# WKV scan, first stage: triangular block evacuated to a contiguous double-buffered tile, with the ScalarE progress counts and its VectorE and TensorE readers

A Trainium2 kernel in raw Bass, reviewed for correctness before it was run.

## The reference

~~~python
import jax, jax.numpy as jnp
from jax import lax
import numpy as np
D_MODEL = 1024
BATCH = 1
SEQ = 1024
DEPTH = 2
GRID_W = 64
CTX_LEN = 256
N_MIXERS = 2
D_INNER = D_MODEL
HEAD_DIM = 64
N_HEADS = D_INNER // HEAD_DIM
N_FGROUPS = 8
FGROUP_DIM = D_INNER // N_FGROUPS
LORA_DECAY = 64
LORA_ICLR = 64
LORA_VRES = 32
N_DIR = 2
N_TSHIFT = 6
N_FOURIER = (DEPTH + 1) // 2
N_RWKV = DEPTH // 2
RMS_EPS = 1e-6
GN_EPS = 64e-5
kernel_name = "fnet_rwkv7_sandwich_adaln_prefix_trunk"
def rmsnorm(x, g):
    x32 = x.astype(jnp.float32)
    y = x32 * lax.rsqrt(jnp.mean(x32 * x32, axis=-1, keepdims=True) + RMS_EPS)
    return (y * g.astype(jnp.float32)).astype(x.dtype)
def modulation(cond, w, b):
    return jnp.split(jax.nn.silu(cond) @ w + b, 3, axis=-1)
def shift_grid(h):
    b_, t, d = h.shape
    g = h.reshape(b_, t // GRID_W, GRID_W, d)
    p = jnp.pad(g, ((0, 0), (1, 1), (1, 1), (0, 0)))
    nb = (p[:, :-2, 1:-1] + p[:, 2:, 1:-1] + p[:, 1:-1, :-2] + p[:, 1:-1, 2:]) * 0.25
    return nb.reshape(b_, t, d)
def shift_seq(h):
    p = jnp.pad(h, ((0, 0), (1, 1), (0, 0)))
    return (p[:, :-2] + p[:, 2:]) * 0.5
def fourier_mixer(h, w_in, w_mix, b_mix, w_out):
    b_, t, _ = h.shape
    u, z = jnp.split(h @ w_in, 2, axis=-1)
    ug = u.reshape(b_, t, N_FGROUPS, FGROUP_DIM).astype(jnp.float32)
    f = jnp.fft.fftn(ug, axes=(1, 3), norm="ortho").real.astype(h.dtype)
    f = jnp.einsum('btgc,gce->btge', f, w_mix).reshape(b_, t, D_INNER) + b_mix
    return (f * jax.nn.silu(z)) @ w_out
def rwkv_features(h, shift_fn, mu, w_in, w0, w1, w2, a0, a1, a2, k_k, k_a, v_res):
    heads = lambda t: t.reshape(t.shape[:-1] + (N_HEADS, HEAD_DIM))
    xs = h[None] + (shift_fn(h) - h)[None] * mu[:, None, None, :]
    r, k, v, gz = jnp.einsum('pbtd,pde->pbte', xs[:4], w_in)
    xv, xw, xa = xs[2], xs[4], xs[5]
    if v_res is not None:
        v_first, v0, v1, v2 = v_res
        v = v + (v_first - v) * jax.nn.sigmoid(v0 + (xv @ v1) @ v2)
    kk = heads(k * k_k).astype(jnp.float32)
    kk = kk / jnp.maximum(jnp.linalg.norm(kk, axis=-1, keepdims=True), 1e-12)
    wz = w0[:, None, None, :] + jnp.einsum('nbtl,nle->nbte', jnp.tanh(jnp.einsum('btd,ndl->nbtl', xw, w1)), w2)
    decay = jnp.exp(-jnp.exp(-jax.nn.softplus(-wz.astype(jnp.float32)) - 0.5))
    a = jax.nn.sigmoid(a0[:, None, None, :] + jnp.einsum('nbtl,nle->nbte', jnp.einsum('btd,ndl->nbtl', xa, a1), a2))
    k_dir = k[None] * (1 + (a - 1) * k_a)
    b = kk[None] * heads(a)
    return heads(r), heads(k_dir), heads(v), kk, heads(decay), b, gz, v
def wkv_scan(state, r, w, k, v, a, b, reverse):
    def step(s, inp):
        r_t, w_t, k_t, v_t, a_t, b_t = inp
        sa = jnp.einsum('bhij,bhj->bhi', s, a_t)
        s = s * w_t[:, :, None, :] + sa[..., None] * b_t[:, :, None, :] + v_t[..., None] * k_t[:, :, None, :]
        return s, jnp.einsum('bhij,bhj->bhi', s, r_t)
    tm = lambda t: jnp.swapaxes(t, 0, 1).astype(jnp.float32)
    state, y = lax.scan(step, state, tuple(tm(t) for t in (r, w, k, v, a, b)), reverse=reverse)
    return state, jnp.swapaxes(y, 0, 1)
def run_scan(state, feats, n, reverse):
    r, k_dir, v, kk, decay, b = feats[:6]
    return wkv_scan(state, r, decay[n], k_dir[n], v, -kk, b[n], reverse)
def rwkv_output(y, feats, r_k, ln_w, ln_b, w_out):
    r, k_dir, v, gz = feats[0], feats[1], feats[2], feats[6]
    b_, t = y.shape[:2]
    mean = jnp.mean(y, axis=-1, keepdims=True)
    var = jnp.mean(jnp.square(y - mean), axis=-1, keepdims=True)
    yn = ((y - mean) * lax.rsqrt(var + GN_EPS)).reshape(b_, t, D_INNER).astype(gz.dtype) * ln_w + ln_b
    bonus = jnp.sum(jnp.sum(r[None] * k_dir * r_k, axis=-1, keepdims=True), axis=0) * v
    return ((yn + bonus.reshape(b_, t, D_INNER)) * jax.nn.silu(gz)) @ w_out
def rwkv_mixer(h_ctx, h_lat, mu, w_in, w0, w1, w2, a0, a1, a2, k_k, k_a, r_k, ln_w, ln_b, w_out,
               v_res_ctx, v_res_lat, ctx_out):
    fc = rwkv_features(h_ctx, shift_seq, mu, w_in, w0, w1, w2, a0, a1, a2, k_k, k_a, v_res_ctx)
    fl = rwkv_features(h_lat, shift_grid, mu, w_in, w0, w1, w2, a0, a1, a2, k_k, k_a, v_res_lat)
    state0 = jnp.zeros((h_lat.shape[0], N_HEADS, HEAD_DIM, HEAD_DIM), jnp.float32)
    y_ctx = 0.0
    y_lat = 0.0
    for n, rev in enumerate((False, True)):
        s_ctx, yc = run_scan(state0, fc, n, rev)
        _, yl = run_scan(s_ctx, fl, n, rev)
        y_ctx = y_ctx + yc
        y_lat = y_lat + yl
    out_lat = rwkv_output(y_lat, fl, r_k, ln_w, ln_b, w_out)
    out_ctx = rwkv_output(y_ctx, fc, r_k, ln_w, ln_b, w_out) if ctx_out else None
    return out_ctx, out_lat, fc[7], fl[7]
def setup_inputs(seed: int = 0) -> dict:
    key = jax.random.key(seed)
    ks = iter(jax.random.split(key, 40))
    nrm = lambda shape, s: jax.random.normal(next(ks), shape, jnp.float32) * s
    nv = max(N_RWKV - 1, 0)
    return {
        "x": nrm((BATCH, SEQ, D_MODEL), 1.0),
        "c": nrm((BATCH, D_MODEL), 1.0),
        "ctx": nrm((BATCH, CTX_LEN, D_MODEL), 1.0),
        "c_ctx": nrm((D_MODEL,), 1.0),
        "mod_w": nrm((DEPTH, D_MODEL, 3 * D_MODEL), D_MODEL ** -0.5),
        "mod_b": nrm((DEPTH, 3 * D_MODEL), 0.02),
        "norm_pre": 1.0 + nrm((DEPTH, D_MODEL), 0.05),
        "norm_post": 1.0 + nrm((DEPTH, D_MODEL), 0.05),
        "f_w_in": nrm((N_FOURIER, D_MODEL, 2 * D_INNER), D_MODEL ** -0.5),
        "f_w_mix": nrm((N_FOURIER, N_FGROUPS, FGROUP_DIM, FGROUP_DIM), FGROUP_DIM ** -0.5),
        "f_b_mix": nrm((N_FOURIER, D_INNER), 0.02),
        "f_w_out": nrm((N_FOURIER, D_INNER, D_MODEL), D_INNER ** -0.5),
        "r_mu": jax.random.uniform(next(ks), (N_RWKV, N_TSHIFT, D_MODEL), jnp.float32),
        "r_w_in": nrm((N_RWKV, 4, D_MODEL, D_INNER), D_MODEL ** -0.5),
        "r_w0": jax.random.uniform(next(ks), (N_RWKV, N_DIR, D_INNER), jnp.float32, minval=-3.0, maxval=0.5),
        "r_w1": nrm((N_RWKV, N_DIR, D_MODEL, LORA_DECAY), D_MODEL ** -0.5),
        "r_w2": nrm((N_RWKV, N_DIR, LORA_DECAY, D_INNER), 0.5 * LORA_DECAY ** -0.5),
        "r_a0": nrm((N_RWKV, N_DIR, D_INNER), 0.5),
        "r_a1": nrm((N_RWKV, N_DIR, D_MODEL, LORA_ICLR), D_MODEL ** -0.5),
        "r_a2": nrm((N_RWKV, N_DIR, LORA_ICLR, D_INNER), LORA_ICLR ** -0.5),
        "r_v0": nrm((nv, D_INNER), 0.5),
        "r_v1": nrm((nv, D_MODEL, LORA_VRES), D_MODEL ** -0.5),
        "r_v2": nrm((nv, LORA_VRES, D_INNER), LORA_VRES ** -0.5),
        "r_k_k": 1.0 + nrm((N_RWKV, D_INNER), 0.1),
        "r_k_a": 1.0 + nrm((N_RWKV, D_INNER), 0.1),
        "r_r_k": nrm((N_RWKV, N_HEADS, HEAD_DIM), 0.1),
        "r_ln_w": 1.0 + nrm((N_RWKV, D_INNER), 0.05),
        "r_ln_b": nrm((N_RWKV, D_INNER), 0.01),
        "r_w_out": nrm((N_RWKV, D_INNER, D_MODEL), D_INNER ** -0.5),
    }
def reference(x, c, ctx, c_ctx, mod_w, mod_b, norm_pre, norm_post, f_w_in, f_w_mix, f_b_mix, f_w_out,
              r_mu, r_w_in, r_w0, r_w1, r_w2, r_a0, r_a1, r_a2, r_v0, r_v1, r_v2,
              r_k_k, r_k_a, r_r_k, r_ln_w, r_ln_b, r_w_out):
    cond_lat = c[:, None, :]
    cond_ctx = c_ctx[None, None, :]
    v_first_ctx = None
    v_first_lat = None
    for i in range(DEPTH):
        last = i == DEPTH - 1
        kind = i % N_MIXERS
        j = i // N_MIXERS
        need_ctx = (not last) or kind == 1
        sh, sc, gt = modulation(cond_lat, mod_w[i], mod_b[i])
        h_lat = rmsnorm(x, norm_pre[i]) * (1 + sc) + sh
        if need_ctx:
            sh_c, sc_c, gt_c = modulation(cond_ctx, mod_w[i], mod_b[i])
            h_ctx = rmsnorm(ctx, norm_pre[i]) * (1 + sc_c) + sh_c
        if kind == 0:
            o_lat = fourier_mixer(h_lat, f_w_in[j], f_w_mix[j], f_b_mix[j], f_w_out[j])
            o_ctx = None if last else fourier_mixer(h_ctx, f_w_in[j], f_w_mix[j], f_b_mix[j], f_w_out[j])
        else:
            if j == 0:
                vres_c = None
                vres_l = None
            else:
                vres_c = (v_first_ctx, r_v0[j - 1], r_v1[j - 1], r_v2[j - 1])
                vres_l = (v_first_lat, r_v0[j - 1], r_v1[j - 1], r_v2[j - 1])
            o_ctx, o_lat, v_c, v_l = rwkv_mixer(
                h_ctx, h_lat, r_mu[j], r_w_in[j], r_w0[j], r_w1[j], r_w2[j], r_a0[j], r_a1[j], r_a2[j],
                r_k_k[j], r_k_a[j], r_r_k[j], r_ln_w[j], r_ln_b[j], r_w_out[j], vres_c, vres_l, not last)
            if j == 0:
                v_first_ctx = v_c
                v_first_lat = v_l
        x = x + gt * rmsnorm(o_lat, norm_post[i])
        if not last:
            ctx = ctx + gt_c * rmsnorm(o_ctx, norm_post[i])
    return x
_drawn_inputs = setup_inputs
def setup_inputs(seed=0):
    import zlib
    import numpy as np
    out = dict(_drawn_inputs(seed))
    spreads = {}
    factors = {'f_b_mix': 3.676, 'r_ln_w': 2.852, 'r_ln_b': 40.768}
    for name, (base, spread) in spreads.items():
        noise = np.random.default_rng([zlib.crc32(name.encode()), seed]).standard_normal(out[name].shape)
        drawn = base * np.exp(spread * noise) if base else spread * noise
        out[name] = __import__('jax').numpy.asarray(drawn.astype(out[name].dtype))
    for name, factor in factors.items():
        out[name] = (out[name] * factor).astype(out[name].dtype)
    return out
~~~

## The kernel before

This version passed the check below.

Parts that the change does not touch are left out, as marked.

~~~python
from contextlib import ExitStack
import numpy as np
import concourse.bass as bass
from concourse import mybir
F32 = mybir.dt.float32
I32 = mybir.dt.int32
AX = mybir.AxisListType.X
ALU = mybir.AluOpType
ACT = mybir.ActivationFunctionType
P = 128
D = 1024
KT = D // P
CTX = 256
LAT = 1024
T = CTX + LAT
HD = 64
LORA = 64
NDIR = 2
CH = 128
NCH = T // CH
FG = P
HALF = LAT // 2
BLK = [(0, 512), (512, 512), (1024, 256)]
RMS_EPS = 1e-6
GN_EPS = 64e-5
DECAY = float(np.exp(-0.5))
VEC = {}
# ... lines 28 to 32 left out
NVEC = sum(v[1] for v in VEC.values())
FEATS = ("kd0", "b0", "sw0", "negkk", "kd1", "b1", "sw1", "r")
NF = len(FEATS)
def lat(a):
    return slice(CTX + a, CTX + LAT)
def build(nc, A):
    es = ExitStack()
    with es:
        held = []
        def sem(name):
            held.append(nc.alloc_semaphore(name=name))
# ... lines 44 to 49 left out
        def dram(name, shape):
            return nc.dram_tensor(name, shape, F32, kind="Internal").ap()
# ... lines 52 to 61 left out
        ps = es.enter_context(nc.psum_tensor("ps", [P, 8, 512], F32))
        vec = es.enter_context(nc.sbuf_tensor("vec", [P, NVEC], F32))
        mod = es.enter_context(nc.sbuf_tensor("mod", [P, 2, 24, 2], F32))
        pre_s = es.enter_context(nc.sbuf_tensor("pre_s", [P, 2, KT, 2], F32))
        post_s = es.enter_context(nc.sbuf_tensor("post_s", [P, 2, KT, 2], F32))
        ones = es.enter_context(nc.sbuf_tensor("ones", [P, P], F32))
        hones = es.enter_context(nc.sbuf_tensor("hones", [P, P], F32))
        ident = es.enter_context(nc.sbuf_tensor("ident", [P, P], F32))
        eps = es.enter_context(nc.sbuf_tensor("eps", [P, 4], F32))
        kam = es.enter_context(nc.sbuf_tensor("kam", [P, KT], F32))
        nkk = es.enter_context(nc.sbuf_tensor("nkk", [P, KT], F32))
        cond = es.enter_context(nc.sbuf_tensor("cond", [P, KT, 2], F32))
        sig = es.enter_context(nc.sbuf_tensor("cond_sig", [P, 2 * KT], F32))
# ... lines 75 to 98 left out
        xt = l0.enter_context(nc.sbuf_tensor("xt", [P, KT, T], F32))
        fgo = l0.enter_context(nc.sbuf_tensor("fgo", [P, KT, T], F32))
        h0 = l0.enter_context(nc.sbuf_tensor("h0", [P, KT, T], F32))
        flat_go = fgo[:].rearrange("p k t -> p (k t)")
        flat_h0 = h0[:].rearrange("p k t -> p (k t)")
        NT = T // P
# ... lines 105 to 108 left out
        with ExitStack() as ph:
            def sb(name, shape):
                return ph.enter_context(nc.sbuf_tensor(name, shape, F32))
# ... lines 112 to 133 left out
            BZ, BX, BY, BCU, BCZ = 0, 1, 2, 7, 5
            PARTS = (1, 2, 5, 6, 3, 7, 4)
            part_done = lambda g, i: g * 7 + PARTS.index(i) + 1
            KEPT, SUMS = {"p1": 1, "p5": 2, "u2": 3}, {"11": 1, "12": 2, "22": 3}
# ... lines 138 to 144 left out
            NM = 3
# ... lines 146 to 160 left out
            AFFINE = ((1, slice(0, CTX)), (0, slice(CTX, CTX + HALF)), (0, slice(CTX + HALF, T)))
            with nc.Block() as block:
# ... lines 163 to 229 left out
                def _(act):
# ... lines 231 to 241 left out
                    for g in range(KT):
                        act.wait_ge(cwp, g + 1)
                        act.activation(cw[:, g, :], ps[:, 6 - g % 2 * 4, 0:256], ACT.Copy).then_inc(cwr, 1)
                    act.wait_ge(mod_done, 6)
                    act.wait_ge(xn_ready, KT)
# ... lines 247 to 249 left out
                    def keep(g, name, i, bank):
                        act.wait_ge(p_mm, part_done(g, i))
                        act.activation(part[name][:], ps[:, bank, :], ACT.Copy).then_inc(p_kept, 1)
                    for g in range(KT):
                        if g:
# ... lines 255 to 267 left out
                        act.wait_ge(c_mm, g * 2 + (1 if g else 2))
                        act.activation(ub[:, 0:CTX], ps[:, BCU, 0:CTX], ACT.Copy).then_inc(u_out, 1)
                        act.wait_ge(p_mm, part_done(g, 4))
                        act.activation(zsig[:, CTX:CTX + HALF], ps[:, BX, :], ACT.Sigmoid).then_inc(zs_out, 1)
                        act.wait_ge(ab_mm, g * 3 + 3)
                        act.activation(ab[:, 8:10, :], ps[:, 0, 0:2 * P].rearrange("p (c e) -> p c e", c=2), ACT.Copy).then_inc(abx_out, 1)
                        act.activation(am[:], ps[0:1, 0, 2 * P:4 * P], ACT.Copy).then_inc(abx_out, 1)
                        act.wait_ge(c_mm, g * 2 + 2)
                        act.activation(zsig[:, 0:CTX], ps[:, BCZ, 0:CTX], ACT.Sigmoid).then_inc(zs_out, 1)
                        act.wait_ge(f_mm, g * 5 + 1)
                        act.activation(qs[:, 0:QUART + 1], ps[:, 6, 0:QUART + 1], ACT.Copy).then_inc(q_out, 1)
                        act.wait_ge(f_mm, g * 5 + 2)
                        act.activation(qs[:, QUART + 1:2 * QUART + 1], ps[:, 7, 0:QUART], ACT.Copy).then_inc(q_out, 1)
                @block.vector
                def _(v):
# ... lines 283 to 331 left out
                    for g in range(KT):
# ... lines 333 to 366 left out
                        L = CTX + HALF
# ... lines 368 to 492 left out
        h1 = l0.enter_context(nc.sbuf_tensor("h1", [P, KT, T], F32))
        fo = l0.enter_context(nc.sbuf_tensor("k_feats", [P, 3, NDIR, T], F32))
# ... lines 495 to 497 left out
        GW = 64
        with ExitStack() as ph:
            def sb(name, shape):
                return ph.enter_context(nc.sbuf_tensor(name, shape, F32))
            slab = [spare[:, s * 3 * D:(s + 1) * 3 * D] for s in range(2)]
            ORDER = [t for t in range(2, NT)] + [0, 1]
# ... lines 504 to 516 left out
            SHIFT_AT = {3: (2,), 4: (3, 4), **{n: (n,) for n in range(5, NT)}}
# ... lines 518 to 533 left out
            with nc.Block() as block:
# ... lines 535 to 606 left out
                def _(act):
# ... lines 608 to 628 left out
                    for c in range(2):
                        for b in range(2):
                            act.activation(postb[:, c, b * 512:b * 512 + 512], ps[:, 4 + 2 * c + b, :], ACT.Copy).then_inc(pb_out, 1)
                    for n in range(NT):
                        out_root(n)
# ... lines 634 to 733 left out
        LB = [(CTX, 512), (CTX + 512, 512)]
        with ExitStack() as ph:
            def sb(name, shape):
                return ph.enter_context(nc.sbuf_tensor(name, shape, F32))
# ... lines 738 to 748 left out
            NPAIR = KT // 2
# ... lines 750 to 765 left out
            PARTS = lambda q: (1, 5, 6, 3, 7, 2, 4) if q else (1, 2, 5, 6, 3, 7, 4)
            OUTS = lambda q: ("12", "22", "11", "21") if q else ("11", "12", "22", "21")
# ... lines 768 to 770 left out
            KEPT = {"p1": 1, "p5": 2, "u2": 3}
            BX, BY, BZ = (0, 5), (1, 6), (2, 7)
            RTILE = lambda i: i // 2 + i % 2 * NPAIR
# ... lines 774 to 782 left out
            g_st = [nc.alloc_semaphore(name=f"g_stored{u}") for u in range(2)]
# ... lines 784 to 786 left out
            KK, KD = 8, 3
# ... lines 788 to 790 left out
            TILES = [(3 + t // 4, t % 4 * P) for t in range(NCH)]
            MIX = {"w": 0, "a": 16, "k": 40, "v": 64, "r": 88, "g": 104}
            UPW = KT
            with nc.Block() as block:
# ... lines 795 to 1028 left out
                def _(act):
# ... lines 1030 to 1048 left out
                    def k_block(j, b):
                        a, n = BLK[b]
                        act.wait_ge(k_mm, j * 3 + b + 1)
                        if b == 0 and j >= 2:
                            act.wait_ge(kk_steps, (j - 2) * KK + 6)
                            act.wait_ge(kd_steps, (j - 2) * KD + 2)
                        act.activation(kn[j % 2][:, a:a + n], ps[:, b, 0:n], ACT.Copy).then_inc(k_out, 1)
                        if b == 0 and j >= 1:
                            act.wait_ge(n_mm, j)
# ... lines 1058 to 1069 left out
                    for b, (a, n) in enumerate(BLK):
                        act.wait_ge(ha_mm, b + 1)
                        act.activation(hida[:, a:a + n], ps[:, 3 + b, 0:n], ACT.Copy).then_inc(ha_out, 1)
                    for j in range(KT):
                        for b in range(3):
# ... lines 1075 to 1079 left out
                    for j in range(KT):
                        for b, (a, n) in enumerate(BLK):
# ... lines 1082 to 1088 left out
                            if b == 0:
                                if j == 1:
                                    act.wait_ge(kk_steps, KT * KK)
                                elif j >= 2:
                                    act.wait_ge(v_st[j % 2], j // 2 * 32)
                            act.activation(v_ch(j)[:, a:a + n], ps[:, b, 0:n], ACT.Copy).then_inc(v_out, 1)
                    def keep(q, name):
                        act.wait_ge(p_mm, part_done(q, {"p1": 1, "p5": 5, "u2": 6}[name]))
# ... lines 1097 to 1103 left out
                        else:
                            act.wait_ge(sw_st[0], KT // 2 * 32)
                        act.activation(part[name], ps[:, (BY if name == "p5" else BX)[q % 2], :], ACT.Copy).then_inc(p_kept, 1)
                    def r_copy(q):
                        act.wait_ge(p_mm, part_done(q, 4))
# ... lines 1109 to 1112 left out
                        else:
                            act.wait_ge(r_st[q % 2], q // 2 * 32)
                            act.wait_ge(rkc, 2 * q - 2)
                        act.activation(ro[q % 2][1][:, 0:512], ps[:, BX[q % 2], :], ACT.Copy).then_inc(r_out, 1)
                    def g_sigmoid(q, o):
                        i, p = OUTS(q).index(o), q - NPAIR
# ... lines 1119 to 1318 left out
        wl = fin.enter_context(nc.sbuf_tensor("w_last", [P, KT, D], F32))
        NL, NH = LAT // P, KT * 2
        ORDER = [t for i in range(NL // 2) for t in (NL // 2 - 1 - i, NL // 2 + i)]
        yi, y, bi, gi = ([fin.enter_context(nc.sbuf_tensor(f"{n}{r}", [P] + s, F32)) for r in range(2)] for n, s in (
            ("y_in", [NDIR, D]), ("y", [D]), ("bonus_in", [KT, P]), ("gate_in", [KT, P])))
        sq = fin.enter_context(nc.sbuf_tensor("y_sq", [P, D], F32))
        sm, sv = ([fin.enter_context(nc.sbuf_tensor(f"{n}{r}", [P, NH], F32)) for r in range(2)] for n in ("y_head_sum", "y_head_var"))
# ... lines 1326 to 1351 left out
        with ExitStack() as ph:
            def sb(name, shape):
                return ph.enter_context(nc.sbuf_tensor(name, shape, F32))
            two = range(2)
            gl, t1 = ([sb(f"{n}{r}", [P] + s) for r in two] for n, s in (("gated", [KT, P]), ("last_scaled_out", [D])))
            x1 = sb("x1", [P, NL, D])
            pd, pb = sb("last_post_diag", [P, KT, P]), sb("last_post_rows", [P, D])
            ss, rs = sb("last_sum_sq", [P, NL]), sb("last_rstd", [P, NL])
            y_in, b_in, g_in = ([sem(f"{n}{r}") for r in two] for n in ("y_in", "bonus_in", "gate_in"))
# ... lines 1361 to 1367 left out
            with nc.Block() as block:
# ... lines 1369 to 1412 left out
                def _(act):
# ... lines 1414 to 1436 left out
                    for b in range(2):
                        act.activation(pb[:, b * 512:b * 512 + 512], ps[:, 2 + b, :], ACT.Copy).then_inc(pb_out, 1)
                    for n in range(NL + 1):
                        if n:
# ... lines 1441 to 1454 left out
                def _(v):
# ... lines 1456 to 1483 left out
                    def out(n):
                        v.wait_ge(o_root, n + 1)
                        v.reciprocal(rs[:, n:n + 1], rs[:, n:n + 1]).then_inc(o_inv, 1)
                        v.wait_ge(o_inv, n + 1)
                        if n == 0:
                            v.wait_ge(pb_out, 2)
                        v.scalar_tensor_tensor(t1[n % 2][:], oband(n), rs[:, n:n + 1], pb[:], ALU.mult, ALU.mult).then_inc(o_used, 1)
                    means(1)
                    gate(0)
                    norm(1)
                    for n in range(NL + 1):
                        if n:
                            out(n - 1)
                        if n + 1 < NL:
                            gate(n + 1)
                        if n + 2 < NL:
                            means(n + 2)
                            norm(n + 2)
CK = 64
LEVELS = (2, 4, 8, 16, 32)
NMASK = 256 + 128 * len(LEVELS)
SETS = 5
REG = {"r": 0, "st": 128, "sa": 256}
PA = {"g0": 1, "g1": 2, "t2": 3, "m2": 4, "t4": 5}
PB = {"m4": 1, "t8": 2, "m8": 3, "t16": 4, "m16": 5, "t32": 6, "mt32": 7}
AA = {"n0": 1, "n1": 2, "m2": 3}
AB = {"m4": 1, "m8": 2, "m16": 3, "xt": 4}
DA = {"x0": 1, "mt1": 2, "m1": 3, "t2": 4, "x1": 5, "mt2": 6, "t4": 7}
DB = {"mt4": 1, "t8": 2, "mt8": 3, "t16": 4, "mt16": 5, "t32": 6}
LAT_ONLY = lambda n: [0, 0] + [n] * (NCH - 2)
PER = {"first": [len(PA)] * NCH, "second": [len(PB)] * NCH, "act_first": [len(AA)] * NCH, "act_second": [len(AB)] * NCH,
       "dve_first": [len(DA)] * NCH, "dve_second": [len(DB)] * NCH, "two": [2] * NCH,
       "operands": [4, 4] + [5] * (NCH - 2), "rmask": LAT_ONLY(2), "y": LAT_ONLY(2),
       "state": [2] * (NCH - 1) + [1]}
def count(per, j, cc, i):
    n = PER[per]
    full, rest = divmod(cc, NCH)
    return j * sum(n) + (full * sum(n) + sum(n[:rest]) + i)
def mirror(cc):
    c = cc % NCH
    return cc - c + (1 - c if c < 2 else NCH + 1 - c)
def scan(nc, es, sem, ps, A, fe_d, v_d, y_d, w_last, first, ones, gate_st):
    load_tile, both_ways, head_sums, centre, squares, square_sums, deviation, inverse, by_deviation = first
    ph = es.enter_context(ExitStack())
    def sb(name, shape, dt=F32):
        return ph.enter_context(nc.sbuf_tensor(name, shape, dt))
    two = range(2)
    B4 = 2 * NDIR
    own = lambda h: slice(h * HD, (h + 1) * HD)
    other = lambda h: own(1 - h)
    tab = sb("scan_tab", [P, 576])
    ident, restart = tab[:, 0:64], tab[:, 448:576]
    xmask = [tab[:, 64 + d * 192:256 + d * 192] for d in range(NDIR)]
    maskf = sb("mask_in", [P, NMASK])
    mask = sb("mask", [P, NMASK], I32)
    F = [sb(f"feat{s}", [P, 1792]) for s in two]
    cum = [sb(f"cum{s}", [P, B4, CK]) for s in two]
    E1 = [sb(f"decay{l}", [P, 272]) for l in range(SETS)]
    E3 = [sb(f"growth{s}", [P, B4, CK]) for s in two]
    bk = [sb(f"bk{s}", [P, B4, 2, CK]) for s in two]
    ar, NG, XG = ([sb(f"{n}{l}", [P, B4, 3, CK]) for l in range(SETS)] for n in ("ar", "NG", "XG"))
    V = [sb(f"V{l}", [P, B4, CK]) for l in range(SETS)]
    MT1 = [sb(f"MT1_{s}", [P, B4, CK]) for s in two]
    MT = [sb(f"MT{q}", [P, B4, CK]) for q in range(3)]
    M_cols = [sb(f"M{s}", [P, B4 * CK + CK]) for s in two]
    TT_cols = {k: [sb(f"TT{k}_{s}", [P, B4 * CK + 2 * k]) for s in two] for k in LEVELS}
    blocks = lambda t: t[:, 0:B4 * CK].rearrange("p (b t) -> p b t", b=B4)
    M, TT = [blocks(t) for t in M_cols], {k: [blocks(t) for t in TT_cols[k]] for k in LEVELS}
    Rs = [sb(f"R{s}", [P, NDIR, CK]) for s in two]
    SP = sb("SP", [P, NDIR, CK])
    S = [sb(f"S{s}", [P, NDIR, CK]) for s in two]
    SA = [sb(f"SA{s}", [P, NDIR, CK]) for s in two]
    Y = [sb(f"Y{s}", [P, B4, CK]) for s in two]
    wl_in = sem("w_last_in")
    y0_in, y0_sum, y0_means, y0_centred, y0_sq, y0_sq_sum, y0_root, y0_inv = (sem(n) for n in (
        "tile0_in", "tile0_sum", "tile0_means", "tile0_centred", "tile0_sq", "tile0_sq_sum", "tile0_root", "tile0_inv"))
    y1_in, y0_normed = sem("tile1_in"), sem("tile0_normed")
    tab_in, mask_in, decay_ones, mask_ready, msk = sem("scan_tab_in"), sem("mask_in"), sem("decay_ones"), sem("mask_ready"), sem("identities")
    warm = sb("exp_warm", [P, 1])
    ld_f, ld_v, y_st = [sem(f"feat_in{s}") for s in two], [sem(f"v_in{l}") for l in range(SETS)], [sem(f"y_stored{s}") for s in two]
    cum_ready, exp_ready, op_ready, sp_ready = sem("cum_ready"), sem("exp_ready"), sem("operands_ready"), sem("sp_ready")
    pa, pb, pr, psa, pst, py = (sem(n) for n in ("pe_first", "pe_second", "pe_r", "pe_sa", "pe_state", "pe_y"))
    aa, ab, ard, asa, ay = (sem(n) for n in ("act_first", "act_second", "act_r", "act_sa", "act_y"))
    v_first = sem("first_v_products")
    da, db, drm, dst = (sem(n) for n in ("dve_first", "dve_second", "dve_rmask", "dve_state"))
    is_lat = lambda cc: cc % NCH >= 2
    par = lambda cc: cc % 2
    lng = lambda cc: cc % SETS
    trd = lambda j, cc: (j * NCH + cc) % 3
    flat = lambda t: t.rearrange("p b t -> p (b t)")
    d4 = lambda a: a.rearrange("p (d b) t -> p d b t", d=2)
    def ge(eng, s, v):
# ... lines 1576 to 1584 left out
    def gp(rows, bank, b, n):
        return ps[rows, bank, b * 192:b * 192 + n * CK]
    def gall(bank, c0, c1):
        return ps[:, bank, 0:384].rearrange("p (b x) -> p b x", b=2)[:, :, c0 * CK:c1 * CK]
    def gout(t, d, c0, c1):
        return t.rearrange("p b c t -> p b (c t)")[:, 2 * d:2 * d + 2, c0 * CK:c1 * CK]
    def chain(sub, name):
        return ps[:, 6 + sub, REG[name]:REG[name] + 2 * CK].rearrange("p (d t) -> p d t", d=2)
    def ybank(sub):
        return ps[:, 2 + sub, 0:2 * CK].rearrange("p (d t) -> p d t", d=2)
    lev = lambda bank: ps[:, bank, 0:256].rearrange("p (b t) -> p b t", b=B4)
    def changed(t, k):
        by_dir = t[:, 0:B4 * CK + 2 * k].rearrange("p (d x) -> p d x", d=2)[:, :, 0:2 * CK]
        return by_dir.rearrange("p d (i y) -> p d i y", y=2 * k)[:, :, :, 0:k]
    def runs(t, k):
# ... lines 1600 to 1602 left out
    def decays(cc, rows, lo, ds):
        return E1[lng(cc)][rows, lo:lo + 2 * ds].rearrange("p (d x) -> p d x", d=2)
    def before(cc, rows):
        return decays(cc, rows, 0, 134)[:, :, 0:132].rearrange("p d (b y) -> p d b y", y=66)[:, :, :, 0:CK]
# ... lines 1607 to 1610 left out
    def pend_turn(c, rows, sub):
        lo, step = (64, 135) if sub == 0 else (130, 3)
        return E1[lng(c)][rows, lo:lo + step + 1:step]
    with nc.Block() as block:
        @block.sync
        def _(sp):
            sp.dma_start(tab[:], A["stab"]).then_inc(tab_in, 16)
            def load_f(j, cc):
                s = par(cc)
                ge(sp, op_ready, count("operands", j, cc - 1, 0))
                sp.dma_start(F[s][:, 0:512], fe_d[j * NCH + cc, :, 0:4].rearrange("p f t -> p (f t)")).then_inc(ld_f[s], 16)
# ... lines 1622 to 1625 left out
            def load_v(j, cc):
                l = lng(cc)
                chunk_done(sp, j, cc - SETS)
                for h in two:
# ... lines 1630 to 1632 left out
            def store_y(j, c):
                s = par(c)
                sp.wait_ge(ay, count("y", j, c, 2))
                for d, cc in ((0, c), (1, mirror(c))):
# ... lines 1637 to 1665 left out
        def _(g):
# ... lines 1667 to 1669 left out
            def state_scaled(j, c, sub):
                l = lng(c)
                g.wait_ge(dst, count("two", j, c, sub) + 1)
                g.tensor_tensor(SP[:], S[sub][:], pend_turn(c, slice(0, P), sub).unsqueeze(2).broadcast_to([P, NDIR, CK]), ALU.mult).then_inc(sp_ready, 1)
            def operands(j, cc):
                s, l = par(cc), lng(cc)
                every = slice(0, P)
                fe = lambda rows, lo, x: F[s][rows, lo:lo + 2 * x].rearrange("p (d x) -> p d x", d=2)[:, :, 0:P].rearrange("p d (b t) -> p d b t", b=2)
                g.wait_ge(exp_ready, count("two", j, cc, 2))
                ge(g, pa, count("first", j, cc - 2, PA["g1"]))
                for slot, lo in ((0, 128), (1, 0)):
                    g.tensor_tensor(d4(bk[s][:, :, slot, :]), fe(every, lo, 768), d4(E3[s][:]), ALU.mult).then_inc(op_ready, 1)
                chunk_done(g, j, cc - SETS)
                if is_lat(cc):
                    g.tensor_tensor(d4(ar[l][:, :, 2, :]), fe(every, 512, 640), upto(cc, every), ALU.mult).then_inc(op_ready, 1)
                g.tensor_tensor(d4(ar[l][:, :, 1, :]), d4(ident.unsqueeze(1).broadcast_to([P, B4, CK])),
                                pend(cc, every).unsqueeze(3).broadcast_to([P, 2, 2, CK]), ALU.mult).then_inc(op_ready, 1)
            def last_operand(j, cc):
                s, l = par(cc), lng(cc)
                every = slice(0, P)
                g.tensor_tensor(d4(ar[l][:, :, 0, :]), F[s][:, 384:896].rearrange("p (d x) -> p d x", d=2)[:, :, 0:P].rearrange("p d (b t) -> p d b t", b=2), before(cc, every), ALU.mult).then_inc(op_ready, 1)
# ... lines 1691 to 1698 left out
                if coming:
                    last_operand(j, c + 3)
            for j in range(KT):
                for c in range(0 if j else -3, NCH):
                    period(j, c, j < KT - 1)
        @block.scalar
        def _(act):
            act.activation(warm[:], ones[:, 0:1], ACT.Exp)
            act.wait_ge(decay_ones, SETS)
            act.wait_ge(tab_in, 16)
            def identities(s):
                for e in [MT1[s]] + [TT[k][s] for k in LEVELS]:
                    act.activation(e[:], ident.unsqueeze(1).broadcast_to([P, B4, CK]), ACT.Copy).then_inc(msk, 1)
            identities(0)
            def exps(j, cc):
                s, l = par(cc), lng(cc)
                act.wait_ge(cum_ready, count("two", j, cc, 2))
                chunk_done(act, j, cc - SETS)
                act.activation(E1[l][:, 0:264].rearrange("p (b y) -> p b y", y=66)[:, :, 1:CK + 1], cum[s][:], ACT.Exp, scale=-DECAY).then_inc(exp_ready, 1)
                ge(act, op_ready, count("operands", j, cc - 2, 2))
                act.activation(E3[s][:], cum[s][:], ACT.Exp, scale=DECAY).then_inc(exp_ready, 1)
            def first_n(j, cc, d):
                act.wait_ge(pa, count("first", j, cc, PA[f"g{d}"]))
                act.activation(gout(NG[lng(cc)], d, 0, 2), gall(0, 0, 2), ACT.Copy).then_inc(aa, 1)
            def first_m2(j, cc):
                act.wait_ge(pa, count("first", j, cc, PA["m2"]))
                act.activation(changed(M_cols[par(cc)], 2), changed(ps[:, 4, :], 2), ACT.Copy).then_inc(aa, 1)
            def second(j, cc, name):
                act.wait_ge(pb, count("second", j, cc, PB["mt32" if name == "xt" else name]))
                if name == "xt":
                    act.activation(x_cols(MT[trd(j, cc)]), x_cols(lev(5)), ACT.Copy).then_inc(ab, 1)
                else:
                    k = int(name[1:])
                    act.activation(changed(M_cols[par(cc)], k), changed(ps[:, 5, :], k), ACT.Copy).then_inc(ab, 1)
            def r(j, c, sub):
                act.wait_ge(pr, count("two", j, c, sub + 1))
                act.activation(Rs[sub][:], chain(sub, "r"), ACT.Copy).then_inc(ard, 1)
            def sa(j, c, sub):
                act.wait_ge(psa, count("two", j, c, sub + 1))
                act.activation(SA[sub][:], chain(sub, "sa"), ACT.Copy).then_inc(asa, 1)
            def y(j, c, sub):
                if sub == 0:
                    ge(act, y_st[par(c)], j * 256 + (c - 2) // 2 * 64)
                act.wait_ge(py, count("y", j, c, sub + 1))
                act.activation(turn(sub, Y[par(c)]), ybank(sub), ACT.Copy).then_inc(ay, 1)
            def period(j, c, ahead):
                A_, B_, Q_ = c + 2 >= 0 and (ahead or c + 2 < NCH), c + 1 >= 0 and (ahead or c + 1 < NCH), c >= 0
# ... lines 1746 to 1779 left out
            act.wait_ge(y0_sq_sum, 1)
            deviation(act, 0).then_inc(y0_root, 1)
        @block.vector
        def _(v):
            v.wait_ge(tab_in, 16)
            v.memset(S[0][:], 0.0).then_inc(dst, 1)
            def masks():
                v.wait_ge(mask_in, 16)
                v.tensor_copy(mask[:], maskf[:]).then_inc(mask_ready, 1)
                v.wait_ge(mask_ready, 1)
                v.wait_ge(msk, 2 * 6)
            def masked(k, cc, bank):
                lo = 256 + LEVELS.index(k) * 128
                return v.copy_predicated(changed(TT_cols[k][par(cc)], k), runs(mask[:, lo:lo + 128], k), changed(ps[:, bank, :], k))
            def cums(j, cc):
                s = par(cc)
                v.wait_ge(ld_f[s], j * 288 + (cc // NCH * 288 + 32 + cc % NCH // 2 * 64))
                ge(v, exp_ready, count("two", j, cc - 2, 2))
                v.tensor_tensor_scan(flat(cum[s][:, 0:2]), restart, F[s][:, 256:384], 0.0, ALU.mult, ALU.add).then_inc(cum_ready, 1)
                v.tensor_tensor_scan(flat(cum[s][:, 2:4])[:, ::-1], restart, F[s][:, 1024:1152][:, ::-1], 0.0, ALU.mult, ALU.add).then_inc(cum_ready, 1)
            def first_mt1(j, cc):
                s = par(cc)
                v.wait_ge(aa, count("act_first", j, cc, AA["n1"]))
                v.copy_predicated(MT1[s][:], mask[:, 0:256].rearrange("p (b t) -> p b t", b=B4), NG[lng(cc)][:, :, 0, :]).then_inc(da, 1)
            def first_m1(j, cc):
                s = par(cc)
                v.wait_ge(da, count("dve_first", j, cc, DA["mt1"]))
                v.transpose(flat(M[s]), flat(MT1[s][:])).then_inc(da, 1)
            def first_x(j, cc, d):
                n = 3 if is_lat(cc) else 2
                v.wait_ge(pa, count("first", j, cc, PA[f"g{d}"]))
                v.tensor_tensor(gout(XG[lng(cc)], d, 0, n), gall(1, 0, n), xmask[d][:, 0:n * CK].unsqueeze(1).broadcast_to([P, 2, n * CK]), ALU.mult).then_inc(da, 1)
            def first_r(j, cc, d):
                v.wait_ge(aa, count("act_first", j, cc, AA[f"n{d}"]))
                v.tensor_tensor(gout(NG[lng(cc)], d, 2, 3), gall(0, 2, 3), xmask[d][:, 128:192].unsqueeze(1).broadcast_to([P, 2, CK]), ALU.mult).then_inc(drm, 1)
            def first_t(j, cc, k):
                v.wait_ge(pa, count("first", j, cc, PA[f"t{k}"]))
                masked(k, cc, 4).then_inc(da, 1)
            def first_mt2(j, cc):
                v.wait_ge(aa, count("act_first", j, cc, AA["m2"]))
                v.transpose(flat(MT[trd(j, cc)][:]), flat(M[par(cc)])).then_inc(da, 1)
            def second_t(j, cc, k):
                v.wait_ge(pb, count("second", j, cc, PB[f"t{k}"]))
                masked(k, cc, 5).then_inc(db, 1)
            def second_mt(j, cc, k):
                v.wait_ge(ab, count("act_second", j, cc, AB[f"m{k}"]))
                v.transpose(flat(MT[trd(j, cc)][:]), flat(M[par(cc)])).then_inc(db, 1)
            def state(j, c, sub):
                if c == NCH - 1 and sub == 1:
# ... lines 1829 to 1834 left out
            def period(j, c, ahead):
                A_, B_, Q_ = c + 2 >= 0 and (ahead or c + 2 < NCH), c + 1 >= 0 and (ahead or c + 1 < NCH), c >= 0
# ... lines 1837 to 1886 left out
        def _(pe):
            pairs = [(d, h) for d in range(NDIR) for h in two]
            def products(j, cc, d):
                s, l = par(cc), lng(cc)
                n = 3 if is_lat(cc) else 2
                if d == 0:
                    pe.wait_ge(op_ready, count("operands", j, cc + 1, 0))
                    ge(pe, aa, count("act_first", j, cc - 1, AA["n1"]))
                    ge(pe, da, count("dve_first", j, cc - 1, DA["x1"]))
                    ge(pe, drm, count("rmask", j, cc, 0))
                else:
                    pe.wait_ge(aa, count("act_first", j, cc, AA["n0"]))
                    pe.wait_ge(da, count("dve_first", j, cc, DA["x0"]))
                    ge(pe, drm, count("rmask", j, cc, 1 if is_lat(cc) else 0))
                for b in two:
                    i = 2 * d + b
                    for h in two:
                        o = own(h)
                        pe.matmul(gp(o, 0, b, n), bk[s][o, i, h, :], ar[l][o, i, 0:n, :], start=True, stop=True)
                    for h in two:
                        o = own(h)
                        mm = pe.matmul(gp(other(h), 1, b, n), bk[s][o, i, 1 - h, :], ar[l][o, i, 0:n, :], start=True, stop=True)
                mm.then_inc(pa, 1)
            def level(out, L, R, done):
                for b in range(B4):
                    for h in two:
                        o = own(h)
                        mm = pe.matmul(out[o, b, :], L[o, b, :], R[o, b, :], start=True, stop=True)
                mm.then_inc(done, 1)
            def t2(j, cc):
                s = par(cc)
                pe.wait_ge(da, count("dve_first", j, cc, DA["m1"]))
                ge(pe, da, count("dve_first", j, cc - 1, DA["t4"]))
                level(lev(4), NG[lng(cc)][:, :, 0, :], M[s], pa)
            def m2(j, cc):
                s = par(cc)
                pe.wait_ge(da, count("dve_first", j, cc, DA["t2"]))
                level(lev(4), MT1[s], TT[2][s], pa)
            def t4(j, cc):
                s = par(cc)
                pe.wait_ge(aa, count("act_first", j, cc, AA["m2"]))
                level(lev(4), NG[lng(cc)][:, :, 0, :], M[s], pa)
            def m4(j, cc):
                s = par(cc)
                pe.wait_ge(da, count("dve_first", j, cc, DA["t4"]))
                ge(pe, ab, count("act_second", j, cc - 1, AB["xt"]))
                level(lev(5), MT[trd(j, cc)], TT[4][s], pb)
            def t(j, cc, k):
                s = par(cc)
                pe.wait_ge(ab, count("act_second", j, cc, AB[f"m{k // 2}"]))
                level(lev(5), NG[lng(cc)][:, :, 0, :], M[s], pb)
            def m(j, cc, k):
                s = par(cc)
                pe.wait_ge(db, count("dve_second", j, cc, DB[f"t{k}"]))
                level(lev(5), MT[trd(j, cc)], TT[k][s], pb)
            def mt32(j, cc):
                s = par(cc)
                pe.wait_ge(db, count("dve_second", j, cc, DB["t32"]))
                level(lev(5), TT[32][s], MT[trd(j, cc)], pb)
            def at(sub, d):
                return 2 * d + (sub if d == 0 else 1 - sub)
            def following(j, c, sub):
                if sub == 0:
                    return (c, 1)
                return (c + 1, 0) if j < KT - 1 or c + 1 < NCH else None
            def v_of_a(j, nx, d):
                c, sub = nx
                i = at(sub, d)
                for h in two:
                    pe.matmul(chain(sub, "r")[own(h), d, :], XG[lng(c)][other(h), i, 0, :], V[lng(c)][other(h), i, :], start=d == 0, stop=False, skip_group_check=True)
            def v_of_k(j, nx, d):
                c, sub = nx
                i = at(sub, d)
                for h in two:
                    mm = pe.matmul(chain(sub, "st")[own(h), d, :], XG[lng(c)][other(h), i, 1, :], V[lng(c)][other(h), i, :], start=False, stop=False, skip_group_check=True)
                return mm
            def v_of_r(j, nx, d):
                c, sub = nx
                i = at(sub, d)
                for h in two:
                    pe.matmul(ybank(sub)[own(h), d, :], XG[lng(c)][other(h), i, 2, :], V[lng(c)][other(h), i, :], start=d == 0, stop=False, skip_group_check=True)
            def v_ready(j, cc):
                pe.wait_ge(ld_v[lng(cc)], j * 128 + (cc // NCH * 128 + 64 + cc % NCH // SETS * 64))
                pe.wait_ge(da, count("dve_first", j, cc, DA["x1"]))
            def has_state(nx):
                return nx != (NCH - 1, 1)
# ... lines 1973 to 1979 left out
            def a_state(j, c, sub):
# ... lines 1981 to 1986 left out
                for d in range(NDIR):
                    for h in two:
                        o = own(h)
                        mm = pe.matmul(chain(sub, "r")[o, d, :], ar[lng(c)][o, at(sub, d), 0, :], S[sub][o, d, :], start=False, stop=True, skip_group_check=True)
                    if nx:
                        v_of_a(j, nx, d)
                mm.then_inc(pr, 1)
            def r_state(j, c, sub):
                nx = following(j, c, sub)
                for d in range(NDIR):
                    if is_lat(c):
                        for h in two:
                            o = own(h)
                            pe.matmul(ybank(sub)[o, d, :], ar[lng(c)][o, at(sub, d), 2, :], S[sub][o, d, :], start=False, stop=False, skip_group_check=True)
                    if nx and has_state(nx):
                        v_of_k(j, nx, d)
# ... lines 2003 to 2018 left out
            def b_state(j, c, sub):
# ... lines 2020 to 2022 left out
                for d, h in pairs:
                    o = own(h)
                    mm = pe.matmul(chain(sub, "st")[o, d, :], NG[lng(c)][o, at(sub, d), 1, :], SA[sub][o, d, :], start=False, stop=True, skip_group_check=True)
                mm.then_inc(pst, 1)
            def y(j, c, sub):
                if sub == 0:
                    pe.wait_ge(drm, count("rmask", j, c, 2))
                for d, h in pairs:
                    o = own(h)
                    mm = pe.matmul(ybank(sub)[o, d, :], NG[lng(c)][o, at(sub, d), 2, :], SA[sub][o, d, :], start=False, stop=True, skip_group_check=True)
                mm.then_inc(py, 1)
            def period(j, c, ahead):
                A_, B_, Q_ = c + 2 >= 0 and (ahead or c + 2 < NCH), c + 1 >= 0 and (ahead or c + 1 < NCH), c >= 0
# ... lines 2036 to 2069 left out
                if A_:
                    m2(j, a)
                if B_:
                    t(j, b, 32)
# ... lines 2074 to 2086 left out
def kernel(x, c, ctx, c_ctx, mod_w, mod_b, norm_pre, norm_post, f_w_in, f_w_mix, f_b_mix, f_w_out,
# ... lines 2088 to 2100 left out
    QUART = HALF // 2
# ... lines 2102 to 2121 left out
    restart = np.tile(np.arange(P) % CK != 0, (P, 1))
# ... lines 2123 to 2140 left out
    A = {k: nc.dram_tensor(f"in_{k}", a.shape, F32, kind="ExternalInput").ap() for k, a in arrays.items()}
    A["out"] = nc.dram_tensor("out", [LAT // P, P, D], F32, kind="ExternalOutput").ap()
# ... lines 2143 to 2146 left out
~~~

## The change

The first 64-column block of each direction's product used to land in slot 0 of `NG`, a strided view held in five sets. The change gives that block its own contiguous tile `AT`, double-buffered by chunk parity, and splits each ScalarE evacuation into one copy to `AT` and one to `NG` slot 1. The masked copy on VectorE can then use flat operands, and the level matmuls read a dense stationary operand. The `AA` milestones are renumbered because `first_n` now increments `aa` twice per direction.

~~~diff
--- before.py
+++ after.py
@@ -1505,9 +1505,9 @@
 SETS = 5
 REG = {"r": 0, "st": 128, "sa": 256}
 PA = {"g0": 1, "g1": 2, "t2": 3, "m2": 4, "t4": 5}
 PB = {"m4": 1, "t8": 2, "m8": 3, "t16": 4, "m16": 5, "t32": 6, "mt32": 7}
-AA = {"n0": 1, "n1": 2, "m2": 3}
+AA = {"n0": 2, "n1": 4, "m2": 5}
 AB = {"m4": 1, "m8": 2, "m16": 3, "xt": 4}
 DA = {"x0": 1, "mt1": 2, "m1": 3, "t2": 4, "x1": 5, "mt2": 6, "t4": 7}
 DB = {"mt4": 1, "t8": 2, "mt8": 3, "t16": 4, "mt16": 5, "t32": 6}
 LAT_ONLY = lambda n: [0, 0] + [n] * (NCH - 2)
@@ -1542,8 +1542,9 @@
     E3 = [sb(f"growth{s}", [P, B4, CK]) for s in two]
     bk = [sb(f"bk{s}", [P, B4, 2, CK]) for s in two]
     ar, NG, XG = ([sb(f"{n}{l}", [P, B4, 3, CK]) for l in range(SETS)] for n in ("ar", "NG", "XG"))
     V = [sb(f"V{l}", [P, B4, CK]) for l in range(SETS)]
+    AT = [sb(f"AT{s}", [P, B4, CK]) for s in two]
     MT1 = [sb(f"MT1_{s}", [P, B4, CK]) for s in two]
     MT = [sb(f"MT{q}", [P, B4, CK]) for q in range(3)]
     M_cols = [sb(f"M{s}", [P, B4 * CK + CK]) for s in two]
     TT_cols = {k: [sb(f"TT{k}_{s}", [P, B4 * CK + 2 * k]) for s in two] for k in LEVELS}
@@ -1718,9 +1719,10 @@
                 ge(act, op_ready, count("operands", j, cc - 2, 2))
                 act.activation(E3[s][:], cum[s][:], ACT.Exp, scale=DECAY).then_inc(exp_ready, 1)
             def first_n(j, cc, d):
                 act.wait_ge(pa, count("first", j, cc, PA[f"g{d}"]))
-                act.activation(gout(NG[lng(cc)], d, 0, 2), gall(0, 0, 2), ACT.Copy).then_inc(aa, 1)
+                act.activation(AT[par(cc)][:, 2 * d:2 * d + 2, :], gall(0, 0, 1), ACT.Copy).then_inc(aa, 1)
+                act.activation(gout(NG[lng(cc)], d, 1, 2), gall(0, 1, 2), ACT.Copy).then_inc(aa, 1)
             def first_m2(j, cc):
                 act.wait_ge(pa, count("first", j, cc, PA["m2"]))
                 act.activation(changed(M_cols[par(cc)], 2), changed(ps[:, 4, :], 2), ACT.Copy).then_inc(aa, 1)
             def second(j, cc, name):
@@ -1799,9 +1801,9 @@
                 v.tensor_tensor_scan(flat(cum[s][:, 2:4])[:, ::-1], restart, F[s][:, 1024:1152][:, ::-1], 0.0, ALU.mult, ALU.add).then_inc(cum_ready, 1)
             def first_mt1(j, cc):
                 s = par(cc)
                 v.wait_ge(aa, count("act_first", j, cc, AA["n1"]))
-                v.copy_predicated(MT1[s][:], mask[:, 0:256].rearrange("p (b t) -> p b t", b=B4), NG[lng(cc)][:, :, 0, :]).then_inc(da, 1)
+                v.copy_predicated(flat(MT1[s][:]), mask[:, 0:256], flat(AT[s][:])).then_inc(da, 1)
             def first_m1(j, cc):
                 s = par(cc)
                 v.wait_ge(da, count("dve_first", j, cc, DA["mt1"]))
                 v.transpose(flat(M[s]), flat(MT1[s][:])).then_inc(da, 1)
@@ -1916,26 +1918,26 @@
             def t2(j, cc):
                 s = par(cc)
                 pe.wait_ge(da, count("dve_first", j, cc, DA["m1"]))
                 ge(pe, da, count("dve_first", j, cc - 1, DA["t4"]))
-                level(lev(4), NG[lng(cc)][:, :, 0, :], M[s], pa)
+                level(lev(4), AT[s], M[s], pa)
             def m2(j, cc):
                 s = par(cc)
                 pe.wait_ge(da, count("dve_first", j, cc, DA["t2"]))
                 level(lev(4), MT1[s], TT[2][s], pa)
             def t4(j, cc):
                 s = par(cc)
                 pe.wait_ge(aa, count("act_first", j, cc, AA["m2"]))
-                level(lev(4), NG[lng(cc)][:, :, 0, :], M[s], pa)
+                level(lev(4), AT[s], M[s], pa)
             def m4(j, cc):
                 s = par(cc)
                 pe.wait_ge(da, count("dve_first", j, cc, DA["t4"]))
                 ge(pe, ab, count("act_second", j, cc - 1, AB["xt"]))
                 level(lev(5), MT[trd(j, cc)], TT[4][s], pb)
             def t(j, cc, k):
                 s = par(cc)
                 pe.wait_ge(ab, count("act_second", j, cc, AB[f"m{k // 2}"]))
-                level(lev(5), NG[lng(cc)][:, :, 0, :], M[s], pb)
+                level(lev(5), AT[s], M[s], pb)
             def m(j, cc, k):
                 s = par(cc)
                 pe.wait_ge(db, count("dve_second", j, cc, DB[f"t{k}"]))
                 level(lev(5), MT[trd(j, cc)], TT[k][s], pb)
~~~

## The check

The check is the build for the chip, then a run in the instruction-level simulator with its race detector on. The run must end, and the outputs must be finite and agree with the reference within bounds. The ways it can end:

A. it passes
B. a data race: two accesses to the same memory (SBUF, PSUM or DRAM) that nothing orders, a PSUM bank conflict among them
C. a semaphore race: a wait that different increments can meet, or an increment or clear that is not ordered with a wait and can change what the wait sees
D. deadlock or hang: instructions wait on each other for ever, whether the build finds the cycle, the simulator stops, or the run times out
E. NaN or inf turns up in an output or on the way
F. wrong values: finite, but they differ from the reference by more than the check allows
G. a read of memory that was never written or still holds another tile's data, or an access out of bounds
H. the build refuses the kernel: no space, an operand or instruction that the hardware rules do not allow, or a check of the builder such as low-precision accumulation
I. the chip stops the program with an error

## The review, before the run

**Increments against waits on `aa`.** Per chunk, `first_n` now fires twice for each of two directions and `first_m2` fires once, which makes five. `AA = {"n0": 2, "n1": 4, "m2": 5}` gives the right offsets inside a chunk.

The per-chunk stride comes from elsewhere: `"act_first": [len(AA)] * NCH`. The diff does not touch that line, and the dict still has three keys. So `count("act_first", j, cc, i)` uses a stride of 3 while the semaphore advances by 5.

For j = 0:
- Chunk 0: waits of 2, 4 and 5 are all correct.
- Chunk 1: n0 waits for 5 (should be 7), n1 for 7 (should be 9), m2 for 8 (should be 10).
- Chunk 2: n1 waits for 10, which chunk 1's `m2` already meets, so it orders nothing within chunk 2.

The deficit grows by two per chunk. Every wait is too low, so nothing can hang here; the waits simply stop protecting.

**PSUM bank 0, chunk 1.** `gp(rows, bank, b, n)` does not depend on d, so both directions write the same columns of bank 0. `products(…, 1)` must therefore wait until ScalarE has read direction 0. Its wait is `pe.wait_ge(aa, count("act_first", j, cc, AA["n0"]))`, now 5, met by chunk 0's `first_m2`.

The other wait, `da` for x0, only says that VectorE has read bank 1. ScalarE's two copies out of bank 0 start from the same g0 event as x0. By these two waits alone, TensorE may overwrite bank 0 while either copy is reading it. In the code shown nothing orders them, and the Trainium skill's PSUM page treats simultaneous access by two engines to one bank and quadrant as a collision.

**`AT`, chunk 1.** `first_mt1` waits for 7, reached after the two direction-0 copies. It then reads all of `flat(AT[s][:])`, including the direction-1 half that ScalarE has not yet written. The direction-1 half of `AT[1]` is not yet written there, so a read of memory that still holds another tile's data is a second way to fail.

**Other `aa` waits.** `t4` and `first_mt2` wait for 8 in chunk 1, which is reached inside n1 and not after the `first_m2` write into `M_cols`. `first_r` and the bank-0 guard on `aa` in `products(…, 0)` drift in the same way.

**`AT` reuse at distance two.** Two buffers are enough if the counts are right. The last reader is `t(j, b, 32)` for chunk x in period x−1. The next write to that parity waits for g0 of chunk x+2, which the period scheme places later in TensorE order. `M[s]` already relies on the same distance. VectorE's earlier `first_mt1` read is covered by the `da` x1 wait in `products`.

**Other semaphores.** `pa`, `da`, `ab` and `pb` keep one increment per dict entry. A single in-order engine increments `aa`, so each threshold has one definite increment that meets it. A semaphore race is unlikely.

**Shapes and layout.** `gall(0, 0, 1)` is [128, 2, 64], matching `AT[..][:, 2 * d:2 * d + 2, :]`. `gout(NG, d, 1, 2)` still fills slot 1, which `b_state` reads; slot 2 still comes from `first_r`. The flat mask, output and data are each 256 wide. `level` indexes `AT[s]` as it does `MT1[s]`. Safe.

**Remaining readers of `NG` slot 0.** All visible uses moved to `AT`: `first_mt1`, `t2`, `t4`, `t`. Safe in the code shown.

**Space.** `AT` adds 2 KiB per partition. The visible scan and final tiles come to roughly 187 KiB against about 208 KiB usable, so it probably fits, though some allocations are left out.

**Numerics.** These are the same fp32 copies into a different tile, with no change in value.

The least trusted place is the stride `[len(AA)] * NCH`, felt first in `products` with d = 1 on chunk 1.

Chances: A 2%, B 81%, C 4%, D 1%, E 3%, F 3%, G 4%, H 1%, I 1%.
Forecast: B.

## The result

The version deadlocked.

~~~text
DeadlockException: Deadlock detected!
simulate(): machine quiescent with 53 timeline(s) still parked — deadlock:
  core 0 I-10092: parked on SemWait { wait: SyncWait { sync_type: semaphore, id: 115, ant_name: Some("identities"), wait_mode: sem_ge_imm, wait_value: Some(12), wait_reg: None }, receive_overhead_ns: 11 }
  core 0 I-13230: parked on DeviceAcquire { device: Engine { engine: PE, component: WAIT_STAGE }, role: OTHER, parts: DeviceParts { mask: 65535, mode: 0 } }
  core 0 I-13230: parked on SemWait { wait: SyncWait { sync_type: semaphore, id: 135, ant_name: Some("act_first"), wait_mode: sem_ge_imm, wait_value: Some(1), wait_reg: None }, receive_overhead_ns: 29 }
  core 0 I-13231: parked on DeviceAcquire { device: Engine { engine: PE, component: WAIT_STAGE }, role: OTHER, parts: DeviceParts { mask: 65535, mode: 0 } }
  core 0 I-13232: parked on DeviceAcquire { device: Engine { engine: PE, component: WAIT_STAGE }, role: OTHER, parts: DeviceParts { mask: 65535, mode: 0 } }
  core 0 I-13233: parked on DeviceAcquire { device: Engine { engine: PE, component: WAIT_STAGE }, role: OTHER, parts: DeviceParts { mask: 65535, mode: 0 } }
  core 0 I-13234: parked on DeviceAcquire { device: Engine { engine: PE, component: WAIT_STAGE }, role: OTHER, parts: DeviceParts { mask: 65535, mode: 0 } }
  core 0 I-13235: parked on DeviceAcquire { device: Engine { engine: PE, component: WAIT_STAGE }, role: OTHER, parts: DeviceParts { mask: 65535, mode: 0 } }
  core 0 I-13236: parked on DeviceAcquire { device: Engine { engine: PE, component: WAIT_STAGE }, role: OTHER, parts: DeviceParts { mask: 65535, mode: 0 } }
  core 0 I-13237: parked on DeviceAcquire { device: Engine { engine: PE, component: WAIT_STAGE }, role: OTHER, parts: DeviceParts { mask: 65535, mode: 0 } }
  core 0 I-5412: parked on SemWait { wait: SyncWait { sync_type: semaphore, id: 127, ant_name: Some("operands_ready"), wait_mode: sem_ge_imm, wait_value: Some(8), wait_reg: None }, receive_overhead_ns: 0 }
  core 0 I-6511: parked on SemWait { wait: SyncWait { sync_type: semaphore, id: 126, ant_name: Some("exp_ready"), wait_mode: sem_ge_imm, wait_value: Some(4), wait_reg: None }, receive_overhead_ns: 35 }
  core 0 I-6512: parked on DeviceAcquire { device: Engine { engine: Pool, component: WAIT_STAGE }, role: OTHER, parts: DeviceParts { mask: 65535, mode: 0 } }
  core 0 I-6513: parked on DeviceAcquire { device: Engine { engine: Pool, component: WAIT_STAGE }, role: OTHER, parts: DeviceParts { mask: 65535, mode: 0 } }
[cut]
~~~

## The repair

A later version passed the same check. Against the failing version:

~~~diff
--- before.py
+++ after.py
@@ -1505,19 +1505,19 @@
 SETS = 5
 REG = {"r": 0, "st": 128, "sa": 256}
 PA = {"g0": 1, "g1": 2, "t2": 3, "m2": 4, "t4": 5}
 PB = {"m4": 1, "t8": 2, "m8": 3, "t16": 4, "m16": 5, "t32": 6, "mt32": 7}
 AA = {"n0": 2, "n1": 4, "m2": 5}
 AB = {"m4": 1, "m8": 2, "m16": 3, "xt": 4}
 DA = {"x0": 1, "mt1": 2, "m1": 3, "t2": 4, "x1": 5, "mt2": 6, "t4": 7}
 DB = {"mt4": 1, "t8": 2, "mt8": 3, "t16": 4, "mt16": 5, "t32": 6}
 LAT_ONLY = lambda n: [0, 0] + [n] * (NCH - 2)
-PER = {"first": [len(PA)] * NCH, "second": [len(PB)] * NCH, "act_first": [len(AA)] * NCH, "act_second": [len(AB)] * NCH,
+PER = {"first": [len(PA)] * NCH, "second": [len(PB)] * NCH, "act_first": [AA["m2"]] * NCH, "act_second": [len(AB)] * NCH,
        "dve_first": [len(DA)] * NCH, "dve_second": [len(DB)] * NCH, "two": [2] * NCH,
        "operands": [4, 4] + [5] * (NCH - 2), "rmask": LAT_ONLY(2), "y": LAT_ONLY(2),
        "state": [2] * (NCH - 1) + [1]}
 def count(per, j, cc, i):
     n = PER[per]
     full, rest = divmod(cc, NCH)
     return j * sum(n) + (full * sum(n) + sum(n[:rest]) + i)
 def mirror(cc):
     c = cc % NCH
~~~

## Why

**The fault.** `first_n` now increments `aa` twice per direction and `first_m2` once, so each chunk adds 5. `AA = {"n0": 2, "n1": 4, "m2": 5}` states the right positions inside a chunk. The stride in `PER`, `"act_first": [len(AA)] * NCH`, still counts dictionary keys and gives 3. The position `n1` = 4 therefore lies beyond one whole stride.

**Where it bites first.** `products(j, cc, 0)` guards bank 0 against the previous chunk with `ge(pe, aa, count("act_first", j, cc - 1, AA["n1"]))`. For j = 0, cc = 0 the chunk index passed is -1. With NCH = 10, `divmod(-1, 10)` is (-1, 9), so the count is -1·30 + 9·3 + 4 = 1.

In the passing version the same line gave -30 + 27 + 2 = -1. No increment was needed there, because no chunk precedes chunk 0. The body of `ge` is left out, but that version ran with -1.

**The cycle.** In TensorE code order, `products(0, 0, 0)` places this wait before its matmuls. Only the last matmul carries `mm.then_inc(pa, 1)`. In ScalarE code order, `first_n(0, 0, 0)` first does `act.wait_ge(pa, count("first", j, cc, PA[f"g{d}"]))`, which is 1, and only then runs the copies that increment `aa`.

In the code shown, nothing else can raise `aa` or `pa` first. `first_m2` needs `pa` at 4. `t2` and `m2` sit behind VectorE steps that need `aa`, and `t4` and the direction-1 `products` wait on `aa` themselves. So TensorE waits for a first `aa`, and ScalarE needs a first `pa` that TensorE has not issued.

**The message.** The tool prints instruction I-13230 parked on `act_first` with `wait_value: Some(1)`, beside PE wait-stage entries. Among the printed waits on `aa`, 30j + 3cc + i equals 1 only for j = 0, chunk index -1, i = 4. That is this line.

The other entries fit a stopped ScalarE:
- `identities` at 12 is the VectorE wait in `masks`, fed in the code shown only by ScalarE.
- `exp_ready` at 4 is `count("two", 0, 1, 2)`, the GpSimd wait in `operands` for chunk 1, also fed by ScalarE.
- `operands_ready` at 8 is `count("operands", 0, 2, 0)`, which matches `load_f` for chunk 3.

**The repair.** Its single line, `"act_first": [AA["m2"]] * NCH`, makes the stride 5. The guard becomes -50 + 45 + 4 = -1 again, and TensorE starts. The later waits become exact too: n0 of chunk 1 is 7 instead of 5. This is a cure and not a silencing, since the expected counts now equal the increments made.

The `AT` tiles, the split copies, the flat `copy_predicated` operands and the changed `level` operands are all unchanged in the version that passed. They need no change: the split copies raised the number of increments, and the fault is the stride that did not follow.

**Not settled.** ScalarE's own parked line is not in the printed output, and the bodies of its `period` and TensorE's are left out. That ScalarE stands exactly at `first_n(0, 0, 0)` is read from the visible functions. The run stopped before the too-low waits of later chunks could matter, so what they would have caused is not run.

## On a chip

It should hang on a chip as well, though that is not run: TensorE would wait for an `aa` increment that ScalarE makes only after TensorE has raised `pa`. This rests on the code and on the Trainium skill's "Debugging Trainium Hangs", which lists unsatisfiable semaphore waits among the causes of kernel hangs.

## The review in hindsight

The review named the cause, `[len(AA)] * NCH` giving a stride of 3 against 5 increments, but chose another letter and gave D 1%.

The step that went wrong is "Every wait is too low, so nothing can hang here". It was checked only for chunk indices of 0 and above, where a stride that is too small cannot raise the count. Several guards pass `cc - 1`, and at cc = 0 the index is -1. There the stride is subtracted, so a small stride raises the count.

"Chunk 0: waits of 2, 4 and 5 are all correct" left out one wait of that same chunk, `ge(pe, aa, count("act_first", j, cc - 1, AA["n1"]))`. The review did mention that guard, but only to say that it and `first_r` "drift in the same way". Putting j = 0, cc = 0 into that guard, so that `count` gets chunk index -1, gives 1. Reading on to `mm.then_inc(pa, 1)` and to the `pa` wait in `first_n` closes the cycle.

The `AT` race it worked out for chunk 1 follows from the arithmetic, but the run never got that far.

## What to carry to other kernels

When a change alters how many times a semaphore is incremented per trip, compare the per-trip stride with the real increments, especially where the stride comes from `len()` of a table of positions. Then evaluate every wait at the first trip, including those that look back to trip -1. A stride that is too small makes the waits on later trips too low, but makes a look-back that reaches before the first trip too high, so one wrong number can give both races and a deadlock. A useful test is that no position in the table exceeds the stride.
